# A change to a kernel

A Trainium2 kernel in raw Bass. Each change is traced through the code before it is run; then its result is given, and at the end why.

## The inputs

From the reference program:

~~~python
D_MODEL = 1024
BATCH = 1
SEQ = 512
DEPTH = 2
DEC_BATCH = 8
DEC_SEQ = 1
PAST_LEN = 512
PAGE_SIZE = 128
N_EVEN = (DEPTH + 1) // 2
N_ODD = DEPTH // 2
POOL_WIDTH = D_MODEL // 2
POOL_WINDOWS = (2, 4, 8, 16)
POOL_GROUP = POOL_WIDTH // len(POOL_WINDOWS)
POOL_BUF = max(POOL_WINDOWS) - 1
DIFF_HEADS = 4
DIFF_HALF = 64
DIFF_HEAD_DIM = 2 * DIFF_HALF
DIFF_WIDTH = DIFF_HEADS * DIFF_HEAD_DIM
Q_BLOCK = 128
EVEN_IN = POOL_WIDTH + 3 * DIFF_WIDTH
EVEN_MIX = POOL_WIDTH + DIFF_WIDTH
REL_BUCKETS = 32
REL_MAX_DIST = 128
GDN_HEADS = 8
GDN_DK = 128
GDN_DV = 128
GDN_CONV = 4
GDN_CHUNK = 64
GDN_QKV = GDN_HEADS * (2 * GDN_DK + GDN_DV)
ODD_IN = GDN_QKV + GDN_HEADS * GDN_DV + 2 * GDN_HEADS
D_FF = -(-8 * D_MODEL // (3 * 256)) * 256
EPS = 1e-6
kernel_name = 'hybrid_pool_diffattn_gdn_decode_step'
~~~

The reference program's inputs, by name, type and shape:

~~~text
x_prompt: float32 [1, 512, 1024]
x_sample: float32 [8, 1, 1024]
cache_k: float32 [40, 1, 128, 4, 128]
cache_v: float32 [40, 1, 128, 4, 128]
page_table: int32 [8, 4]
state_pool: float32 [1, 8, 15, 512]
state_conv: float32 [1, 8, 3, 3072]
state_delta: float32 [1, 8, 8, 128, 128]
norm_mix: float32 [2, 1024]
norm_ffn: float32 [2, 1024]
norm_final: float32 [1024]
rel_bias: float32 [32, 4]
w_in_even: float32 [1, 1024, 2048]
pool_w: float32 [1, 4, 128, 128]
pool_scale: float32 [1, 512]
lambda_q1: float32 [1, 64]
lambda_k1: float32 [1, 64]
lambda_q2: float32 [1, 64]
lambda_k2: float32 [1, 64]
subln_w: float32 [1, 128]
w_out_even: float32 [1, 1024, 1024]
w_in_odd: float32 [1, 1024, 4112]
conv_w: float32 [1, 4, 3072]
a_log: float32 [1, 8]
dt_bias: float32 [1, 8]
o_norm: float32 [1, 128]
w_out_odd: float32 [1, 1024, 1024]
w_gate_up: float32 [2, 1024, 5632]
w_down: float32 [2, 2816, 1024]
~~~

## The kernel

This version passes the check below. Parts that the changes do not touch are left out, as marked.

~~~python
import concourse.bass as bass
from concourse import mybir
from contextlib import ExitStack
D, SEQ, NDEC, PAST, PAGE = 1024, 512, 8, 512, 128
T = SEQ + NDEC
CH = T // 2
KD = D // 128
H0, HALF = 4, 64
PW = (2, 4, 8, 16)
DFF = 2816
KF = DFF // 128
HG = 8
OUT1_CALLS = (4, 5, 8, 10, 12, 15, 16)
NPG = PAST // PAGE
WS = 64.0
EPS = 1e-6
LAM0 = 0.2
NEG = -1e30
# ... lines 19 to 21 left out
UNIT = KF * 128
PHASES = (("in0", 8, 2, KD * 256), ("out0", 4, 2, KD * 256), ("gu0", 22, 2, KD * 256), ("dn0", 8, 1, UNIT),
          ("in1", 16, 2, KD * 256), ("out1", 4, 2, KD * 256), ("gu1", 22, 2, KD * 256), ("dn1", 8, 1, UNIT))
FIRST_UNIT, FIRST_TILE, WORDS = {}, {}, []
# ... lines 26 to 30 left out
UNITS = _u
# ... lines 32 to 40 left out
P_MIX, P_FFN, P_FIN, P_POOL, P_SUB, P_ONORM, P_N = 0, 16, 32, 40, 44, 45, 46
def hybrid_trunk(nc, xT, w_in0, w_out0, w_gu, w_dn, w_in1, w_out1, params, convw, wab, gates, cache_k, cache_v, pages,
# ... lines 43 to 46 left out
    MUL, ADD, SUB, MAX, MIN = ALU.mult, ALU.add, ALU.subtract, ALU.max, ALU.min
    ctx = ExitStack()
    with ctx:
        def sb(name, shape, dt=f32):
            return ctx.enter_context(nc.sbuf_tensor(name, shape, dt))
        def sem(name):
            return ctx.enter_context(nc.semaphore(name))
        hT = sb("hT", [128, KD, T])
# ... lines 55 to 59 left out
        rstd = sb("rstd", [128, T])
        sq = sb("sq", [128, 2, T])
        ssq = sb("ssq", [128, T])
        par = sb("par", [128, P_N])
        ident = sb("ident", [128, 128])
        ones = sb("ones", [128, 128])
        onesD = sb("onesD", [128, 128])
        onesH = sb("onesH", [128, 128])
        epsc = sb("epsc", [128, 3])
# ... lines 69 to 72 left out
        pm = [P[:, 2 * j:2 * j + 2, 0:CH] for j in range(2)]
        stat = P[:, 4:6, 0:CH]
# ... lines 75 to 149 left out
        gD, bD = (a2(64).rearrange("p (h b) -> p h b", h=HG) for _ in range(2))
# ... lines 151 to 165 left out
        fh = a1(KF * T, f16).rearrange("p (a t) -> p a t", t=T)
        fl = a1(KF * T, f16).rearrange("p (a t) -> p a t", t=T)
# ... lines 168 to 170 left out
        yf = arena[:, 2 * KF * T // 2:2 * KF * T // 2 + KD * T].rearrange("p (a t) -> p a t", t=T)
        scratch = nc.dram_tensor("bias_scratch", (4, 128 * SKEW), f32).ap()
        x_in, x2_in, c_in = sem("x_in"), sem("x2_in"), sem("c_in")
        kv_in = [sem(f"kv_in{i}") for i in range(NKV)]
        w_in = [sem(f"w_in{i}") for i in range(2)]
        consts = sem("consts")
        hi_ready, lo_ready = sem("hi_ready"), sem("lo_ready")
        mm_done, pm_free = sem("mm_done"), sem("pm_free")
        z_hi, z_lo, sq_ready, ssq_ready, stat_ready = (sem("z_hi"), sem("z_lo"),
                                                                sem("sq_ready"), sem("ssq_ready"), sem("stat_ready"))
# ... lines 181 to 187 stand in the diff
        vt_ps, vt_done = sem("vt_ps"), sem("vt_done")
        dq_ready, s_ready, s_read, nm_ready, exp_done, a_ready = (sem("dq_ready"), sem("s_ready"), sem("s_read"),
                                                                    sem("nm_ready"), sem("exp_done"), sem("a_ready"))
        at_ps, at_done, pv_done, o_evac = sem("at_ps"), sem("at_done"), sem("pv_done"), sem("o_evac")
        kv_used, dp_ready, comb_ready, ad_ps, ad_done = (sem("kv_used"), sem("dp_ready"),
                                                         sem("comb_ready"), sem("ad_ps"), sem("ad_done"))
        dec_o = sem("dec_o")
        d_ready, pool_ps, m_hi, m_lo = sem("d_ready"), sem("pool_ps"), sem("m_hi"), sem("m_lo")
        osq, ostat, oln, ors_ready, yn_ready = (sem("osq"), sem("ostat"), sem("oln"), sem("ors_ready"),
                                                sem("yn_ready"))
        dext = sem("dext")
        l1_in, l1_free, ab_split, ab_ps, ab_step, rows_ready, tok_ps, tok_done = (
            sem("l1_in"), sem("l1_free"), sem("ab_split"), sem("ab_ps"), sem("ab_step"), sem("rows_ready"),
            sem("tok_ps"), sem("tok_done"))
        conv_done, tail_done, convd_done, csilu = (sem("conv_done"), sem("tail_done"), sem("convd_done"),
                                                   sem("csilu"))
        nsq, nstat, nln, nrs, nq = sem("nsq"), sem("nstat"), sem("nln"), sem("nrs"), sem("nq")
        head_done = {e: sem(f"head_{e}") for e in HEAD_TILES}
        S = {n: head_done[e] for e, tiles in HEAD_TILES.items() for n in tiles}
# ... lines 207 to 211 left out
        st_in = [sem(f"st_in{i}") for i in range(2)]
        st_out = [sem(f"st_out{i}") for i in range(2)]
        dprep, kqs_ps, du, du_ps, krow_s, urow_s, um_s, outer_ps, sdec, snew, zsilu = (
            sem("dprep"), sem("kqs_ps"), sem("du"), sem("du_ps"), sem("krow_s"),
            sem("urow_s"), sem("um_s"), sem("outer_ps"), sem("sdec"), sem("snew"), sem("zsilu"))
        o1sq, o1stat, o1ln, o1rs, yo, yz, m1_hi, m1_lo = (sem("o1sq"), sem("o1stat"), sem("o1ln"), sem("o1rs"),
                                                          sem("yo"), sem("yz"), sem("m1_hi"), sem("m1_lo"))
# ... lines 219 to 221 left out
        def paired(ap):
            return ap.rearrange("p (c n) -> p c n", c=2)
        @block.sync
        def _(sp):
            def weights(src, u, j, index, words):
                if not isinstance(u, int) or u >= 2:
                    sp.wait_ge(hi_ready, u - 1)
                    sp.wait_ge(lo_ready, u - 1)
                sp.dma_start(stage[:, j, 0:words], src[index].rearrange("a p n -> (a p) n")
                             if not isinstance(index, int) else src[index]).then_inc(w_in[j], 16)
            def stream(src, name, skip=0, until=None):
                base = FIRST_UNIT[name]
                n, words = [(c, w) for a, c, _, w in PHASES if a == name][0]
                with sp.Fori(skip // 2, (until or n) // 2) as i:
                    for j in range(2):
                        weights(src, base + 2 * i + j, j, bass.ds(2 * i + j, 1), words)
            sp.dma_start(par[:, :], params).then_inc(x_in, 16)
            sp.dma_start(hT[:, 0:4, :], xT[:, 0:4, :]).then_inc(x_in, 16)
            weights(w_in0, 0, 0, 0, WORDS[0])
            sp.dma_start(hT[:, 4:8, :], xT[:, 4:8, :]).then_inc(x2_in, 16)
# ... lines 242 to 272 left out
            sp.wait_ge(pm_free, FIRST_TILE["out0"])
# ... lines 274 to 281 left out
            stream(w_gu[0], "gu0", until=8)
            sp.wait_ge(pm_free, FIRST_TILE["gu0"])
# ... lines 284 to 304 left out
                sp.dma_start(o_ds[h], dS[:, h % 2, :]).then_inc(st_out[h % 2], 16)
                if h + 2 < HG:
                    sp.wait_ge(st_out[h % 2], 16 * (h // 2 + 1))
                    sp.dma_start(dS[:, h % 2, :], delta_state[h + 2]).then_inc(st_in[h % 2], 16)
            sp.wait_ge(convd_done, 2 * HG)
            sp.dma_start(o_ct, tail).then_inc(outs, 16)
            sp.dma_start(o_cs, cext).then_inc(outs, 16)
            sp.wait_ge(*G("s", 4 * HG))
            sp.dma_start(o_dp, sall).then_inc(outs, 16)
# ... lines 314 to 324 stand in the diff
                sp.wait_ge(st_out[j], 16 * NDEC // 2)
        @block.gpsimd
        def _(pool):
            steps = [0]
            def link(ins):
                steps[0] += 1
                ins.then_inc(pool_step, 1)
                pool.wait_ge(pool_step, steps[0])
# ... lines 333 to 336 left out
            nc.gpsimd.memset(onesD[:, :], 1.0 / D)
            nc.gpsimd.memset(onesH[:, :], 1.0 / 128)
            nc.gpsimd.memset(epsc[:, 0:1], EPS * WS * WS)
            nc.gpsimd.memset(epsc[:, 1:2], EPS)
            nc.gpsimd.memset(epsc[:, 2:3], EPS * 128)
            nc.gpsimd.memset(upad[:, :, 0:16], 0.0)
            nc.gpsimd.memset(qk2, 0.0)
            pool.nop().then_inc(consts, 1)
            pool.wait_ge(c_in, 16 * 8)
            for h in range(H0):
                link(nc.gpsimd.tensor_copy(tabB[0:33, h, :], tab[0:33, h:h + 1].to_broadcast([33, 128])))
            for m in range(2):
# ... lines 349 to 356 stand in the diff
                            pool.wait_ge(stat_ready, b)
                        ins = nc.gpsimd.tensor_copy(ssq[:, :], sq[:, 0, :])
                    else:
                        ins = nc.gpsimd.tensor_tensor(ssq[:, :], ssq[:, :], sq[:, k % 2, :], ADD)
                    ins.then_inc(ssq_ready, 1)
                    pool.wait_ge(ssq_ready, KD * b + k + 1)
            sum_squares(0)
            pool.wait_ge(strip_out, 16)
# ... lines 365 to 367 left out
            pool.wait_ge(pm_free, 4)
            for g, w in enumerate(PW):
                src = upad[:, g, 0:16 + SEQ]
                for l in range(g + 1):
                    s, lo = 1 << l, (2 << l) - 1
                    dst = win[:, l % 2, :]
                    link(nc.gpsimd.tensor_tensor(dst[:, lo:], src[:, lo:], src[:, lo - s:16 + SEQ - s], ADD))
# ... lines 375 to 387 left out
            sum_squares(1)
            def ffn_up(layer):
                name = f"gu{layer}"
                def body(i):
                    t = FIRST_TILE[name] + 4 * i
                    f = 2 * (11 * layer + i)
                    for j in range(2):
                        pool.wait_ge(silu_done, f + j + 1)
                        pool.wait_ge(pm_free, t + 2 + j + 1)
                        nc.gpsimd.tensor_tensor(gu[:, j, :], gt[:, j, :], ut[:, j, :], MUL).then_inc(prod_done, 1)
                    for j in range(2):
                        pool.wait_ge(f_hi, f + j + 1)
                        nc.gpsimd.tensor_tensor(fl[:, bass.ds(2 * i + j, 1), :], gu[:, j:j + 1, :],
                                                fh[:, bass.ds(2 * i + j, 1), :], SUB).then_inc(f_lo, 1)
# ... lines 402 to 405 left out
            sum_squares(2)
            pool.wait_ge(pm_free, FIRST_TILE["in1"])
# ... lines 408 to 410 left out
            def tail_of(h, kind):
                pool.wait_ge(pm_free, FIRST_TILE["in1"] + 4 * h + kind + 1)
                nc.gpsimd.tensor_copy(tail[:, 8 * kind + h, :], pre[:, (3 * h + kind) % 2, SEQ:SEQ + 11]
                                      ).then_inc(tail_done, 1)
            def decode_conv(h, kinds):
# ... lines 416 to 420 left out
                for i in range(4):
                    wt = cw[:, i, a].unsqueeze(2).to_broadcast([128, n, NDEC])
                    link(nc.gpsimd.tensor_tensor(dst if i == 0 else ctmp[:, 0:n, :], cext[:, a, :, i], wt, MUL))
                    if i > 0:
                        link(nc.gpsimd.tensor_tensor(dst, dst, ctmp[:, 0:n, :], ADD))
                pool.nop().then_inc(convd_done, 1)
            def square(h, kind):
# ... lines 428 to 431 left out
                nc.gpsimd.tensor_tensor(sq[:, kind, :], x, x, MUL).then_inc(nsq, 1)
# ... lines 433 to 494 left out
                    select_head(p)
                    tail_of(p, 2)
                    square(p, 0)
                    square(p, 1)
                    decode_conv(p, (2,))
                    normalize(p, 0)
                    normalize(p, 1)
            gate_out(HG - 1)
# ... lines 503 to 513 stand in the diff
                act.wait_ge(w_in[j], 16)
                nc.scalar.activation(wh[:, j, 0:words], stage[:, j, 0:words], ACT.Copy, scale=WS).then_inc(hi_ready, 1)
            def next_split(name, i, j):
                base, per = FIRST_UNIT[name], [p for a, _, p, _ in PHASES if a == name][0]
                if isinstance(i, int) and base + 2 * i + j + 2 >= UNITS:
                    return
                words = WORDS[base + 2 * i + j + 2] if isinstance(i, int) else WORDS[base + j + 2]
                act.wait_ge(w_in[j], 16 * (base // 2 + i + 2))
                act.wait_ge(mm_done, FIRST_TILE[name] + per * (2 * i + j + 1))
                nc.scalar.activation(wh[:, j, 0:words], stage[:, j, 0:words], ACT.Copy, scale=WS).then_inc(hi_ready, 1)
            def square_tile(b, k):
                if KD * b + k >= 2:
                    act.wait_ge(ssq_ready, KD * b + k - 1)
                nc.scalar.activation(sq[:, k % 2, :], hT[:, k, :], ACT.Square).then_inc(sq_ready, 1)
            def norm_tile(b, k, name):
                act.wait_ge(pm_free, FIRST_TILE[name] + k + 1)
                if b < 4:
                    nc.scalar.activation(zh[:, k, :], hT[:, k, :], ACT.Copy,
                                         scale=par[:, NORM[b] + k:NORM[b] + k + 1]).then_inc(z_hi, 1)
                else:
                    nc.scalar.activation(yf[:, k, :], hT[:, k, :], ACT.Copy, scale=par[:, P_FIN + k:P_FIN + k + 1]
                                         ).then_inc(z_hi, 1)
                square_tile(b, k)
            def norm_factor(b):
                act.wait_ge(stat_ready, b + 1)
                c = epsc[:, 0:1] if b < 4 else epsc[:, 1:2]
                nc.scalar.activation(paired(rstd[:, :]), stat, ACT.Ln, scale=WS * WS if b < 4 else 1.0, bias=c
                                     ).then_inc(ln_done, 1)
                act.wait_ge(ln_done, b + 1)
                nc.scalar.activation(rstd[:, :], rstd[:, :], ACT.Exp, scale=-0.5).then_inc(rstd_ready, 1)
            act.preload_act_table_set("natural_log_exp_and_others")
            for half in range(2):
                act.wait_ge(*((x_in, 32) if half == 0 else (x2_in, 16)))
                for k in range(4 * half, 4 * half + 4):
                    nc.scalar.activation(zh[:, k, :], hT[:, k, :], ACT.Copy, scale=par[:, NORM[0] + k:NORM[0] + k + 1]
                                         ).then_inc(z_hi, 1)
                if half == 0:
# ... lines 551 to 558 left out
            next_split("in0", 0, 0)
            for h in range(H0):
                act.wait_ge(strip_ps, h + 1)
                nc.scalar.activation(strips[:, h, :].rearrange("p (c n) -> p c n", c=2),
                                     P[:, 6:8, 0:NB // 2] if h % 2 == 0 else P[:, 4:6, 0:NB // 2], ACT.Copy
                                     ).then_inc(strip_ready, 1)
            act.wait_ge(lam_ps, 1)
            nc.scalar.activation(lame, P[:, 6, 0:2], ACT.Exp).then_inc(act_step, 1)
            next_split("in0", 0, 1)
            for i in range(1, 4):
                for j in range(2):
                    if i + j < 4:
                        next_split("in0", i, j)
            for c in range(4):
                act.wait_ge(vt_ps, c + 1)
                nc.scalar.activation(vtok[:, c, :], P[:, 4 + c, :], ACT.Copy).then_inc(vt_done, 1)
            next_split("in0", 3, 1)
            for s in range(16):
# ... lines 577 to 579 left out
                for m in range(2):
                    nc.scalar.activation(pr[:, m, 0:w], pr[:, m, 0:w], ACT.Exp, bias=nm[:, m:m + 1],
# ... lines 582 to 585 left out
                nc.scalar.activation(aT[:, 0:w], P[:, 6, 0:w], ACT.Copy).then_inc(at_done, 1)
                if qt == 3:
                    act.wait_ge(pv_done, s + 1)
                    nc.scalar.activation(oT[:, h, 0:SEQ], P[:, 7, :], ACT.Copy).then_inc(o_evac, 1)
                if s == 8:
                    act.wait_ge(dp_ready, 1)
                    nc.scalar.activation(td[0:64, :], td[0:64, :], ACT.Exp, bias=tsm[0:64, 1:2],
                                         accum_out=tsm[0:64, 2:3]).then_inc(act_step, 1)
                if s == 10:
                    act.wait_ge(ad_ps, 1)
                    act.wait_ge(consts, 3)
                    nc.scalar.activation(aD, P[:, 0, 128:160], ACT.Copy)
                    for g in range(NPG):
                        v = apad[:, g * 256:(g + 1) * 256]
                        for h1 in range(H0):
                            ins = nc.scalar.activation(v[:, h1:h1 + 36 * 7 + 1:36], P[:, 0, g * 32 + h1:g * 32 + 32:4],
                                                       ACT.Copy)
                    ins.then_inc(ad_done, 1)
                if qt == 2:
                    g = h
                    act.wait_ge(pool_ps, g + 1)
                    nc.scalar.activation(paired(mh[:, g, :]), P[:, 2:4, 0:CH], ACT.Copy,
                                         scale=par[:, P_POOL + g:P_POOL + g + 1]).then_inc(m_hi, 1)
            act.wait_ge(kv_used, 2 * NDEC)
            nc.scalar.activation(td[0:32, 0:512], P[0:32, 1, :], ACT.Copy).then_inc(ad_done, 1)
            def mix_hi(h):
                act.wait_ge(yn_ready, h + 1)
                nc.scalar.activation(mh[:, 4 + h, :], yn[h % 2], ACT.Copy).then_inc(m_hi, 1)
            act.wait_ge(dec_o, 1)
            for h in range(H0):
                if h >= 2:
                    act.wait_ge(ostat, h - 1)
                nc.scalar.activation(sq[:, h % 2, :], oT[:, h, :], ACT.Square).then_inc(osq, 1)
            for h in range(H0):
# ... lines 620 to 622 left out
                nc.scalar.activation(paired(ors[h % 2]), P[:, 4 + 2 * (h % 2):6 + 2 * (h % 2), 0:CH], ACT.Ln,
                                     bias=epsc[:, 1:2]).then_inc(oln, 1)
                act.wait_ge(oln, h + 1)
                nc.scalar.activation(ors[h % 2], ors[h % 2], ACT.Exp, scale=-0.5).then_inc(ors_ready, 1)
# ... lines 627 to 629 left out
            def project_out(name, b):
                for i in range(2 if name[:3] == "out" else 4):
                    for j in range(2):
                        for k in ((4 * i + 2 * j, 4 * i + 2 * j + 1) if name[:3] == "out" else (2 * i + j,)):
                            norm_tile(b, k, name)
                        next_split(name, i, j)
                norm_factor(b)
            def ffn_up(layer):
                name = f"gu{layer}"
                act.preload_act_table(ACT.Silu)
                def body(i):
                    t = FIRST_TILE[name] + 4 * i
                    f = 2 * (11 * layer + i)
                    for j in range(2):
                        act.wait_ge(pm_free, t + j + 1)
# ... lines 645 to 655 left out
            project_out("out0", 1)
            ffn_up(0)
            project_out("dn0", 2)
            act.wait_ge(l1_in, 16 * 5)
            nc.scalar.activation(wabh.rearrange("p k n -> p (k n)"), wabf, ACT.Copy, scale=WS).then_inc(ab_split, 1)
            nc.scalar.activation(gate[0:8, 2:3], gate[0:8, 0:1], ACT.Exp).then_inc(ab_step, 1)
            act.wait_ge(ab_step, 2)
            nc.scalar.activation(rowt[32:40, 1, :], rowt[32:40, 0, :], ACT.Exp, scale=-1.0)
            nc.scalar.activation(rowt[0:8, 1, :], rowt[0:8, 1, :], ACT.Exp).then_inc(ab_step, 1)
            act.wait_ge(ab_step, 3)
            nc.scalar.activation(rowt[0:8, 1, :], rowt[0:8, 1, :], ACT.Ln, bias=ones[0:8, 0:1]).then_inc(ab_step, 1)
            def norm_l2(h, kind):
# ... lines 668 to 671 left out
                nc.scalar.activation(paired(rs2[:, kind, :]), stat, ACT.Ln, scale=128.0 if kind == 0 else 1.0,
                                     bias=epsc[:, 2:3] if kind == 0 else epsc[:, 1:2]).then_inc(nln, 1)
                act.wait_ge(nln, m + 1)
                nc.scalar.activation(rs2[:, kind, :], rs2[:, kind, :], ACT.Exp, scale=-0.5).then_inc(nrs, 1)
# ... lines 676 to 681 left out
            def silu_vz(h):
                act.wait_ge(pm_free, FIRST_TILE["in1"] + 4 * h + 4)
# ... lines 684 to 687 left out
            def head_square(h):
# ... lines 689 to 692 left out
                nc.scalar.activation(ssq[:, :], oh1[:, h % 2, :], ACT.Square).then_inc(o1sq, 1)
            def head_factor(h):
# ... lines 695 to 697 left out
                nc.scalar.activation(paired(ors1), stat, ACT.Ln, bias=epsc[:, 1:2]).then_inc(o1ln, 1)
                act.wait_ge(o1ln, h + 1)
                nc.scalar.activation(ors1, ors1, ACT.Exp, scale=-0.5).then_inc(o1rs, 1)
            def head_hi(h):
                act.wait_ge(yz, h + 1)
                nc.scalar.activation(mh1[:, h, :], yn1, ACT.Copy).then_inc(m1_hi, 1)
            next_split("in1", 0, 0)
# ... lines 705 to 710 left out
            nc.scalar.activation(tokm, P[:, 6, 0:160].rearrange("p (c n) -> p c n", c=4), ACT.Copy
                                 ).then_inc(tok_done, 1)
            def evac(dst, bank, ready, name, h):
                act.wait_ge(*G(ready, h + 1))
                nc.scalar.activation(dst, P[:, bank, :], ACT.Copy).then_inc(S[name], 1)
            for h in range(HG):
                p, n = h + 1, h - 1
                act.wait_ge(*G("gb_ps", h + 1))
                nc.scalar.activation(gamB, P[:, 2, :], ACT.Exp).then_inc(S["gam"], 1)
                nc.scalar.activation(gD[:, h, :], P[:, 7, 0:8], ACT.Exp).then_inc(S["gd"], 1)
# ... lines 721 to 723 left out
                nc.scalar.activation(et, et, ACT.Exp).then_inc(S["et"], 1)
                nc.scalar.activation(kd4, d4, ACT.Exp).then_inc(S["kd4"], 1)
                act.preload_act_table(ACT.Silu)
                next_split("in1", h, 1)
# ... lines 728 to 732 left out
                for c in range(4):
                    ins = nc.scalar.activation(Kd[:, c * 128:(c + 1) * 128], P[:, 7, c * 128:(c + 1) * 128], ACT.Copy,
                                               scale=kd4[:, c:c + 1])
# ... lines 736 to 741 left out
                for c in range(4):
                    ins = nc.scalar.activation(bV[:, c * 128:(c + 1) * 128], P[:, 5, c * 128:(c + 1) * 128], ACT.Copy,
                                               scale=tokm[:, c, 32 + h:33 + h])
# ... lines 745 to 748 left out
                for l in range(3):
                    act.wait_ge(*G("x_ps", 3 * h + l + 1))
                    nc.scalar.activation(dt2_x, P[:, 5, :], ACT.Copy).then_inc(S["x"], 1)
                    if l == 0:
# ... lines 753 to 755 left out
                        nc.scalar.activation(krow[0:8, :], P[0:8, 4, 32:160], ACT.Copy).then_inc(krow_s, 1)
                    if l == 1:
                        act.wait_ge(du_ps, h + 1)
                        nc.scalar.activation(urow[0:8, :], P[0:8, 4, 160:288], ACT.Copy).then_inc(urow_s, 1)
                if p < HG:
                    next_split("in1", p, 0)
# ... lines 762 to 766 left out
                    norm_l2(p, 0)
                act.wait_ge(*G("o_ps", h + 1))
                if h >= 2:
                    act.wait_ge(yo, h - 1)
                nc.scalar.activation(oh1[:, h % 2, 0:SEQ], P[:, 7, :], ACT.Copy).then_inc(S["o"], 1)
                if p < HG:
                    norm_l2(p, 1)
                head_square(h)
            head_factor(HG - 1)
# ... lines 776 to 782 stand in the diff
            def link(ins):
                steps[0] += 1
                ins.then_inc(dve_step, 1)
                dve.wait_ge(dve_step, steps[0])
            def split_lo(u, j, words):
                dve.wait_ge(hi_ready, u + 1)
                nc.vector.scalar_tensor_tensor(out=wl[:, j, 0:words], in0=stage[:, j, 0:words], scalar=WS,
                                               in1=wh[:, j, 0:words], op0=MUL, op1=SUB).then_inc(lo_ready, 1)
            def next_split(name, i, j):
                base = FIRST_UNIT[name]
                if isinstance(i, int) and base + 2 * i + j + 2 >= UNITS:
                    return
                words = WORDS[base + 2 * i + j + 2] if isinstance(i, int) else WORDS[base + j + 2]
                split_lo(base + 2 * i + j + 2, j, words)
            def norm_lo(b, k):
                dve.wait_ge(z_hi, KD * b + k + 1)
                nc.vector.scalar_tensor_tensor(out=zl[:, k, :], in0=hT[:, k, :],
                                               scalar=par[:, NORM[b] + k:NORM[b] + k + 1], in1=zh[:, k, :],
# ... lines 801 to 809 left out
            dve.wait_ge(rstd_ready, 1)
            for u in range(8):
                for j in range(2):
                    t = 2 * u + j
                    dve.wait_ge(mm_done, t + 1)
                    if t < 4:
                        nc.vector.tensor_tensor(paired(upad[:, t, 16:]), pm[j], paired(rstd[:, :]), MUL
                                                ).then_inc(pm_free, 1)
                    else:
                        nc.vector.scalar_tensor_tensor(out=paired(qkv[:, t - 4, :]), in0=pm[j],
                                                       scalar=HALF ** -0.5 if t < 8 else 1.0,
                                                       in1=paired(rstd[:, :]), op0=MUL, op1=MUL).then_inc(pm_free, 1)
                if u < 7:
                    next_split("in0", u // 2, u % 2)
                if u == 2:
                    dve.wait_ge(act_step, 1)
                    nc.vector.scalar_tensor_tensor(out=nlam, in0=lame[:, 1:2], scalar=-LAM0, in1=lame[:, 0:1],
                                                   op0=ADD, op1=SUB).then_inc(lam_ready, 1)
                if u == 1:
                    dve.wait_ge(pm_free, 4)
                    link(nc.vector.tensor_copy(ext[:, :, :, 15], upad[:, :, 16 + SEQ:]))
                    for g, w in enumerate(PW):
                        ins = nc.vector.tensor_reduce(out=extsum[:, g, :], in_=ext[:, g, :, 16 - w:], axis=AX.X, op=ADD)
                    link(ins)
                    dve.nop().then_inc(dext, 1)
                if u == 5:
                    dve.wait_ge(pm_free, 8)
                    dve.wait_ge(consts, 2)
                    for m in range(2):
                        part = slice(64 * m, 64 * m + 64)
                        for half in range(2):
                            for b in range(4):
                                at = 264 * b + 32 * half + m
                                nc.vector.tensor_copy(qpad[half][part, at:at + 66 * 3 + 1:66],
                                                      qkv[part, 0:4, SEQ + 4 * half + b])
            dve.wait_ge(x_in, 32)
            link(nc.vector.tensor_scalar(subw, par[:, P_SUB:P_SUB + 1], 1 - LAM0, None, MUL))
            dve.wait_ge(pm_free, 16)
# ... lines 848 to 854 left out
            next_split("in0", 3, 1)
            def decode_softmax(s):
# ... lines 857 to 862 left out
                elif s == 9:
                    link(nc.vector.scalar_tensor_tensor(out=tsm[0:64, 3:4], in0=sel[0:64, 1:2], scalar=nlam[0:64, :],
                                                        in1=sel[0:64, 0:1], op0=MUL, op1=ADD))
# ... lines 866 to 872 left out
            for s in range(16):
# ... lines 874 to 877 left out
                for m in range(2):
                    dve.wait_ge(s_ready, 2 * s + m + 1)
                    nc.vector.tensor_tensor_reduce(out=pr[:, m, 0:w], in0=P[:, 4 + m, 0:w], in1=biasT[:, h, 512 - w:],
                                                   scale=1.0, scalar=NEG, op0=ADD, op1=MAX,
# ... lines 882 to 889 left out
                nc.vector.scalar_tensor_tensor(out=am[:, 0:w], in0=pr[:, 0, 0:w], scalar=rl[:, 0:1],
                                               in1=pr[:, 1, 0:w], op0=MUL, op1=ADD).then_inc(a_ready, 1)
                decode_softmax(s)
                if qt == 3:
                    g = h
                    dve.wait_ge(m_hi, g + 1)
                    nc.vector.scalar_tensor_tensor(out=paired(ml[:, g, :]), in0=P[:, 2:4, 0:CH],
                                                   scalar=par[:, P_POOL + g:P_POOL + g + 1], in1=paired(mh[:, g, :]),
# ... lines 898 to 919 left out
            def project_out(name, b):
                pairs = name[:3] == "out"
                for i in range(2 if pairs else 4):
                    for j in range(2):
                        ks = (4 * i + 2 * j, 4 * i + 2 * j + 1) if pairs else (2 * i + j,)
                        for n, k in enumerate(ks):
                            slot = n if pairs else j
                            dve.wait_ge(mm_done, FIRST_TILE[name] + k + 1)
                            nc.vector.scalar_tensor_tensor(out=paired(hT[:, k, :]), in0=pm[slot], scalar=1 / WS,
                                                           in1=paired(hT[:, k, :]), op0=MUL, op1=ADD
                                                           ).then_inc(pm_free, 1)
                        if b < 4:
                            for k in ks:
                                norm_lo(b, k)
                        next_split(name, i, j)
            def ffn_up(layer, b):
                name = f"gu{layer}"
                dve.wait_ge(rstd_ready, b + 1)
                def body(i):
                    t = FIRST_TILE[name] + 4 * i
                    f = 2 * (11 * layer + i)
                    for part, dst in enumerate((gt, ut)):
                        for j in range(2):
                            dve.wait_ge(mm_done, t + 2 * part + j + 1)
                            if not isinstance(i, int) or i > 0:
                                dve.wait_ge(prod_done, f + j - 1)
                            nc.vector.tensor_tensor(paired(dst[:, j, :]), pm[j], paired(rstd[:, :]), MUL
                                                    ).then_inc(pm_free, 1)
# ... lines 948 to 955 left out
            def leave(h, kind):
                t = FIRST_TILE["in1"] + 4 * h + kind
                acc = pm[kind % 2] if h == 0 else pm[0]
                dve.wait_ge(mm_done, t + 1)
# ... lines 960 to 968 left out
                nc.vector.tensor_tensor(paired(dst), acc, paired(rstd[:, :]), MUL).then_inc(pm_free, 1)
# ... lines 970 to 974 left out
            dve.wait_ge(rstd_ready, 3)
# ... lines 976 to 981 left out
            def convolve(h, kind, i):
                a, e = 8 * kind + h, 3 * h + kind
                x, c = pre[:, e % 2, :], qkvc[:, h % 2, kind, 0:SEQ]
                if i == 0:
                    dve.wait_ge(pm_free, FIRST_TILE["in1"] + 4 * h + kind + 1)
# ... lines 987 to 1008 left out
            def split_quarter(u, j, c):
                q = slice(c * UQ, (c + 1) * UQ)
                dve.wait_ge(hi_ready, u + 1)
                ins = nc.vector.scalar_tensor_tensor(out=wl[:, j, q], in0=stage[:, j, q], scalar=WS,
                                                     in1=wh[:, j, q], op0=MUL, op1=SUB)
                if c == 3:
                    ins.then_inc(lo_ready, 1)
# ... lines 1016 to 1019 left out
            def add(dst, bank, src, ready, name, count, op=ADD):
                dve.wait_ge(*G(ready, count))
                if op == ADD:
                    nc.vector.tensor_tensor(dst, P[:, bank, :], src, ADD).then_inc(S[name], 1)
                else:
                    nc.vector.tensor_tensor(dst, src, P[:, bank, :], SUB).then_inc(S[name], 1)
            def head_scale(h):
# ... lines 1027 to 1029 left out
                nc.vector.scalar_tensor_tensor(out=yn1, in0=oh1[:, h % 2, :], scalar=par[:, P_ONORM:P_ONORM + 1],
                                               in1=ors1, op0=MUL, op1=MUL).then_inc(yo, 1)
            def decode_update(h):
# ... lines 1033 to 1042 left out
                nc.vector.tensor_tensor(oh1[:, h % 2, SEQ:], od, t8, ADD).then_inc(du, 1)
# ... lines 1044 to 1049 left out
            def decode_state(h):
# ... lines 1051 to 1053 left out
                nc.vector.tensor_tensor(v, P[:, 2:4, :], v, ADD).then_inc(snew, 1)
            dve.wait_ge(tok_done, 1)
            for h in range(HG):
# ... lines 1057 to 1084 left out
                nc.vector.scalar_tensor_tensor(out=four(ya), in0=four(ddt), scalar=-1.0,
                                               in1=ident[:, :].unsqueeze(1).to_broadcast([128, 4, 128]),
                                               op0=MUL, op1=ADD).then_inc(S["y1"], 1)
# ... lines 1088 to 1129 left out
                for c in range(4):
# ... lines 1131 to 1139 left out
                    else:
                        dve.wait_ge(*G("s", 4 * h + c))
                        nc.vector.scalar_tensor_tensor(out=dst, in0=sping[:, (c - 1) % 2, :],
                                                       scalar=gamB[:, c * 128 + 127:c * 128 + 128], in1=P[:, 3, cc],
                                                       op0=MUL, op1=ADD).then_inc(S["s"], 1)
                    if p < HG:
                        split_quarter(FIRST_UNIT["in1"] + 2 * p + 2, 0, c)
                if p < HG - 1:
                    leave(p, 3)
# ... lines 1149 to 1160 stand in the diff
                for k in range(nk) if ks is None else ks:
                    if ready is not None:
                        ready(k)
                    o = woff + k * stride
                    for w, x in ((wh, xh), (wh, xl), (wl, xh)):
                        for c in range(2):
                            mm = nc.tensor.matmul(pm[j][:, c, :], w[:, wslot, o:o + 128],
                                                  x[:, k, c * CH:(c + 1) * CH],
                                                  start=(k == 0 and w is wh and x is xh),
                                                  stop=(k == nk - 1 and w is wl))
                return mm
            def unit(name, i, j, xh, xl, ready=None, between=None):
                base, per, words = FIRST_UNIT[name], *[(p, w) for a, _, p, w in PHASES if a == name][0]
                pe.wait_ge(hi_ready, base + 2 * i + j + 1)
                pe.wait_ge(lo_ready, base + 2 * i + j + 1)
                nk = KF if per == 1 else KD
                for n in range(per):
                    slot = n if per == 2 else j
                    t = FIRST_TILE[name] + per * (2 * i + j) + n
                    if not isinstance(t, int) or t >= 2:
                        pe.wait_ge(pm_free, t - 1)
                    product(slot, j, 128 * n, xh, xl, nk, words // nk, ready=ready if n == 0 else None
# ... lines 1183 to 1190 stand in the diff
                with pe.Fori(max(first, 1), n) as i:
                    for j in range(2):
                        unit(name, i, j, xh, xl)
            def phase_in_two(name, xh, xl, early, done, mid, ready):
                base, t = FIRST_UNIT[name], FIRST_TILE[name]
                pe.wait_ge(hi_ready, base + 1)
                pe.wait_ge(lo_ready, base + 1)
                pe.wait_ge(pm_free, t - 1)
                if done < early:
                    product(0, 0, 0, xh, xl, KD, 256, range(done, early), ready)
                mid()
                pe.wait_ge(pm_free, t)
                product(1, 0, 128, xh, xl, KD, 256, range(early), ready)
                for n in range(2):
                    product(n, 0, 128 * n, xh, xl, KD, 256, range(early, KD), ready).then_inc(mm_done, 1)
                unit(name, 0, 1, xh, xl)
                phase(name, xh, xl, first=1)
# ... lines 1208 to 1211 left out
            def statistics(b):
                pe.wait_ge(ssq_ready, KD * (b + 1))
                if b > 0:
                    pe.wait_ge(rstd_ready, b)
                for c in range(2):
                    mm = nc.tensor.matmul(stat[:, c, :], onesD[:, :], ssq[:, c * CH:(c + 1) * CH], start=True, stop=True)
                mm.then_inc(stat_ready, 1)
            unit("in0", 0, 0, zh, zl, z_ready(0))
            pe.wait_ge(consts, 1)
            statistics(0)
            pe.wait_ge(tabB_ready, 1)
            pe.wait_ge(c_in, 16 * 8)
            for h in range(H0):
                if h == 1:
                    pe.wait_ge(rstd_ready, 1)
# ... lines 1227 to 1235 left out
            unit("in0", 0, 1, zh, zl)
            phase("in0", zh, zl, first=1)
            pe.wait_ge(pm_free, 16)
            pe.wait_ge(rstd_ready, 1)
# ... lines 1240 to 1293 left out
            for s in range(16):
# ... lines 1295 to 1304 left out
                if qt == 2:
# ... lines 1306 to 1308 left out
                    for c in range(2):
                        mm = nc.tensor.matmul(P[:, 2 + c, 0:CH], poolw[:, h, :], dT[:, c * CH:(c + 1) * CH],
# ... lines 1311 to 1344 left out
            def f_ready(layer):
                def wait(k):
                    pe.wait_ge(f_lo, KF * layer + k + 1)
                return wait
# ... lines 1349 to 1352 left out
            pe.wait_ge(rstd_ready, 3)
# ... lines 1354 to 1375 left out
            def project_part(h, part):
                kind, k = divmod(part, KD)
                u, n = 2 * h + kind // 2, kind % 2
                if k == 0:
                    pe.wait_ge(hi_ready, FIRST_UNIT["in1"] + u + 1)
                    pe.wait_ge(lo_ready, FIRST_UNIT["in1"] + u + 1)
                    pe.wait_ge(pm_free, FIRST_TILE["in1"] + 4 * h + kind)
# ... lines 1383 to 1387 left out
                if k == KD - 1:
                    mm.then_inc(mm_done, 1)
# ... lines 1390 to 1399 left out
            def ready(h, *names):
# ... lines 1401 to 1409 left out
            def output_part(k):
                if k == 0:
                    pe.wait_ge(hi_ready, FIRST_UNIT["out1"] + 1)
                    pe.wait_ge(lo_ready, FIRST_UNIT["out1"] + 1)
                    pe.wait_ge(pm_free, FIRST_TILE["out1"])
                pe.wait_ge(m1_lo, k + 1)
                product(0, 0, 0, mh1, ml1, KD, 256, (k,))
            pe.wait_ge(pm_free, FIRST_TILE["in1"] + 4)
            pe.wait_ge(tok_done, 1)
            for h in range(HG):
                q, k, v = (qkvc[:, h % 2, i, 0:SEQ] for i in range(3))
                done, calls = [0], [0]
                def fill(n):
                    first = 28 if h == HG - 1 else 0
                    last = 28 if h == HG - 2 else 32
                    for part in range(first + done[0], min(first + done[0] + n, last)):
# ... lines 1426 to 1431 left out
                ready(h, "selb")
                if h >= 1:
                    pe.wait_ge(*G("s", 4 * h))
                    ready(h - 1, "o")
# ... lines 1436 to 1448 left out
                ready(h, "kb")
                chunks(4, k, kbg_w, "kk_ps")
                ready(h, "gd", "bd")
                turn(7, k, "tk_ps")
                fill(3)
                ready(h, "nt")
                turn(6, nt_z, "n_ps")
                fill(2)
                ready(h, "kbg")
                turn(4, kbg_w, "tkb_ps")
                fill(1)
                ready(h, "d", "dt", "gam")
# ... lines 1461 to 1463 left out
                ready(h, "d2", "dt2", "nf", "kd")
                chunks(6, dt2_x, d2_8, "d4_ps")
                chunks(7, d2_8, dt2_x, "dt4_ps")
                ready(h, "y1")
                chunks(2, d2_8, ya, "y2_ps")
                ready(h, "at")
# ... lines 1470 to 1472 left out
                ready(h, "d4", "dt4", "y2", "kp")
# ... lines 1474 to 1476 left out
                ready(h, "d8", "y3")
# ... lines 1478 to 1486 left out
                ready(h, "bv")
# ... lines 1488 to 1514 left out
                for c in range(4):
                    cc = slice(c * 128, (c + 1) * 128)
                    s_prev = sping[:, (c - 1) % 2, :]
                    if c == 1:
                        ready(h, "w", "qd")
# ... lines 1520 to 1529 left out
                    nc.tensor.matmul(P[:, 3, cc], Kd[:, cc], ets_nf_u[:, cc], start=True, stop=True
                                     ).then_inc(S["ds_ps"], 1)
                    mm = nc.tensor.matmul(P[:, 7, cc], ets_nf_u[:, cc], At[:, cc], start=(c == 0), stop=True)
                    if c == 0:
                        fill(1)
                mm.then_inc(S["o_ps"], 1)
                fill(4)
            def out1_mid():
                pe.wait_ge(*G("s", 4 * HG))
# ... lines 1539 to 1546 stand in the diff
    import concourse.bacc as bacc
    from concourse.bass_utils import run_bass_kernel_spmd
    a = {k: np.asarray(v) for k, v in inputs.items()}
    f = np.float32
    def units(w, width):
        k, n = w.shape
        return np.ascontiguousarray(w.reshape(k // 128, 128, n // width, width).transpose(2, 1, 0, 3)
                                    ).reshape(n // width, 128, -1)
    def rows(v):
# ... lines 1556 to 1626 left out
~~~

## The check

Each version is built for the chip and then run in the instruction-level simulator with its race detector on. The run must end, and the outputs must be finite and agree with the reference within bounds. A version can fail by a data race, a semaphore race, a deadlock, NaN or inf, wrong values, a read of memory that it has not written, or a refusal by the build. The simulator fills memory that was never written with NaN and refuses most reads of bytes that still belong to an earlier tile. The race detector takes semaphore waits and drains, with what follows from them, as order. Queue order serves between TensorE's matmuls and transposes, except in the row-tile case below; on another engine it does not order a compute instruction's write after an earlier compute instruction's read, whatever the distance. It also counts as data races, when nothing orders them, two engines on one PSUM bank and 32-partition quadrant, reads included; two matmuls from different row tiles of one tiling mode into one bank and quadrant; and two Pool instructions in which different Q7 cores both read or both write the same 16 partitions, the cores being counted from each operand's start partition. A wait on an engine's compute instruction covers its earlier compute instructions. Most reads of SBUF or PSUM bytes last written under another tensor's name are refused, padding included.

## Change 1, to the kernel above

~~~diff
--- before.py
+++ after.py
@@ -181,7 +181,7 @@
         ln_done, rstd_ready = sem("ln_done"), sem("rstd_ready")
         silu_done, prod_done, f_hi, f_lo = sem("silu_done"), sem("prod_done"), sem("f_hi"), sem("f_lo")
         outs, dve_step, pool_step, act_step = sem("outs"), sem("dve_step"), sem("pool_step"), sem("act_step")
-        y_dve, y_pool = sem("y_dve"), sem("y_pool")
+        y_dve, h_half, sq_half, stat_half = sem("y_dve"), sem("h_half"), sem("sq_half"), sem("stat_half")
         tabB_ready, strip_ps, strip_ready, strip_out, bias_in = (sem("tabB_ready"), sem("strip_ps"),
                                                                  sem("strip_ready"), sem("strip_out"), sem("bias_in"))
         lam_pr, lam_ps, lam_ready = sem("lam_pr"), sem("lam_ps"), sem("lam_ready")
@@ -314,11 +314,8 @@
             stream(w_out1, "out1", skip=2)
             stream(w_gu[1], "gu1")
             stream(w_dn[1], "dn1")
-            for k in (0, 1, 3, 2, 4, 6, 5, 7):
-                if k % 3 == 2:
-                    sp.wait_ge(y_pool, k // 3 + 1)
-                else:
-                    sp.wait_ge(y_dve, 2 * (k // 3) + k % 3 + 1)
+            for k in range(KD):
+                sp.wait_ge(y_dve, KD + k + 1)
                 sp.dma_start(o_y[:, k, :], yf[:, k, :]).then_inc(outs, 16)
             sp.wait_ge(outs, 16 * (7 + KD))
             for j in range(2):
@@ -349,8 +346,8 @@
                 link(nc.gpsimd.tensor_copy(tab64[0:33, :].rearrange("p (b h m) -> p b h m", b=NDEC, m=2)[:, :, :, m],
                                            tab[0:33, :].unsqueeze(1).to_broadcast([33, NDEC, H0])))
             pool.nop().then_inc(tabB_ready, 1)
-            def sum_squares(b):
-                for k in range(KD):
+            def sum_squares(b, n=KD):
+                for k in range(n):
                     pool.wait_ge(sq_ready, KD * b + k + 1)
                     if k == 0:
                         if b > 0:
@@ -503,11 +500,7 @@
             gate_lo(HG - 1)
             sum_squares(3)
             ffn_up(1)
-            sum_squares(4)
-            pool.wait_ge(rstd_ready, 5)
-            pool.wait_ge(z_hi, 5 * KD)
-            for k in range(2, KD, 3):
-                nc.gpsimd.tensor_tensor(yf[:, k, :], yf[:, k, :], rstd[:, :], MUL).then_inc(y_pool, 1)
+            sum_squares(4, KD - 1)
         @block.scalar
         def _(act):
             def split_hi(u, j, words):
@@ -776,7 +769,25 @@
             head_hi(HG - 1)
             project_out("out1", 3)
             ffn_up(1)
-            project_out("dn1", 4)
+            name = "dn1"
+            for i in range(4):
+                for j in range(2):
+                    if 2 * i + j < KD - 1:
+                        norm_tile(4, 2 * i + j, name)
+                    next_split(name, i, j)
+            act.wait_ge(ssq_ready, 4 * KD + 6)
+            for c in range(2):
+                act.wait_ge(h_half, c + 1)
+                nc.scalar.activation(sq[:, 1, c * CH:(c + 1) * CH], hT[:, KD - 1, c * CH:(c + 1) * CH], ACT.Square
+                                     ).then_inc(sq_half, 1)
+            nc.scalar.activation(yf[:, KD - 1, :], hT[:, KD - 1, :], ACT.Copy, scale=par[:, P_FIN + KD - 1:P_FIN + KD]
+                                 ).then_inc(z_hi, 1)
+            for c in range(2):
+                half = rstd[:, c * CH:(c + 1) * CH]
+                act.wait_ge(stat_half, c + 1)
+                nc.scalar.activation(half, stat[:, c, :], ACT.Ln, bias=epsc[:, 1:2]).then_inc(ln_done, 1)
+                act.wait_ge(ln_done, 4 + c + 1)
+                nc.scalar.activation(half, half, ACT.Exp, scale=-0.5).then_inc(rstd_ready, 1)
         @block.vector
         def _(dve):
             steps = [0]
@@ -1149,12 +1160,28 @@
             head_scale(HG - 1)
             project_out("out1", 3)
             ffn_up(1, 3)
-            project_out("dn1", 4)
-            dve.wait_ge(rstd_ready, 5)
+            name = "dn1"
+            for i in range(4):
+                for j in range(2):
+                    k = 2 * i + j
+                    dve.wait_ge(mm_done, FIRST_TILE[name] + k + 1)
+                    if k < KD - 1:
+                        nc.vector.scalar_tensor_tensor(out=paired(hT[:, k, :]), in0=pm[j], scalar=1 / WS,
+                                                       in1=paired(hT[:, k, :]), op0=MUL, op1=ADD).then_inc(pm_free, 1)
+                    next_split(name, i, j)
+            for c in range(2):
+                half = hT[:, KD - 1, c * CH:(c + 1) * CH]
+                nc.vector.scalar_tensor_tensor(out=half, in0=pm[1][:, c, :], scalar=1 / WS, in1=half, op0=MUL, op1=ADD
+                                               ).then_inc(h_half, 1)
             dve.wait_ge(z_hi, 5 * KD)
-            for k in range(KD):
-                if k % 3 < 2:
-                    nc.vector.tensor_tensor(yf[:, k, :], yf[:, k, :], rstd[:, :], MUL).then_inc(y_dve, 1)
+            for c in range(2):
+                dve.wait_ge(rstd_ready, 4 + c + 1)
+                if c == 0:
+                    for k in range(KD):
+                        nc.vector.tensor_tensor(yf[:, k, 0:CH], yf[:, k, 0:CH], rstd[:, 0:CH], MUL).then_inc(y_dve, 1)
+                else:
+                    for k in range(KD):
+                        nc.vector.tensor_tensor(yf[:, k, CH:T], yf[:, k, CH:T], rstd[:, CH:T], MUL).then_inc(y_dve, 1)
         @block.tensor
         def _(pe):
             def product(j, wslot, woff, xh, xl, nk, stride, ks=None, ready=None):
@@ -1183,8 +1210,8 @@
                             ).then_inc(mm_done, 1)
                     if n == 0 and between is not None:
                         between()
-            def phase(name, xh, xl, ready=None, between=None, first=0):
-                n = [c for a, c, _, _ in PHASES if a == name][0] // 2
+            def phase(name, xh, xl, ready=None, between=None, first=0, until=None):
+                n = until or [c for a, c, _, _ in PHASES if a == name][0] // 2
                 if first == 0:
                     unit(name, 0, 0, xh, xl, ready, between)
                     unit(name, 0, 1, xh, xl)
@@ -1539,8 +1566,21 @@
                 stat_head(HG - 1)
             phase_in_two("out1", mh1, ml1, HG - 1, len(OUT1_CALLS), out1_mid, lambda k: pe.wait_ge(m1_lo, k + 1))
             phase("gu1", zh, zl, z_ready(3), lambda: statistics(3))
-            phase("dn1", fh, fl, f_ready(1))
-            statistics(4)
+            phase("dn1", fh, fl, f_ready(1), until=3)
+            unit("dn1", 3, 0, fh, fl)
+            pe.wait_ge(hi_ready, UNITS)
+            pe.wait_ge(lo_ready, UNITS)
+            pe.wait_ge(pm_free, FIRST_TILE["dn1"] + KD - 2)
+            product(1, 1, 0, fh, fl, KF, 128, range(18))
+            pe.wait_ge(ssq_ready, 4 * KD + 7)
+            pe.wait_ge(rstd_ready, 4)
+            for c in range(2):
+                nc.tensor.matmul(stat[:, c, :], onesD[:, :], ssq[:, c * CH:(c + 1) * CH], start=True, stop=False)
+            product(1, 1, 0, fh, fl, KF, 128, range(18, KF)).then_inc(mm_done, 1)
+            for c in range(2):
+                pe.wait_ge(sq_half, c + 1)
+                nc.tensor.matmul(stat[:, c, :], onesD[:, :], sq[:, 1, c * CH:(c + 1) * CH], start=False, stop=True
+                                 ).then_inc(stat_half, 1)
 NORM = (P_MIX, P_FFN, P_MIX + 8, P_FFN + 8)
 def kernel(**inputs):
     import numpy as np
~~~

### Trace

1. Hunks in order.
 - Semaphores: `y_pool` goes; `h_half`, `sq_half`, `stat_half` arrive.
 - SP: output stores wait `y_dve >= KD + k + 1`.
 - Pool: `sum_squares(b, n=KD)`, called as `(4, KD - 1)`; its final multiplies on `yf` go.
 - ACT: `project_out("dn1", 4)` is written out; tile 7 is squared by halves into `sq[:, 1]`, and Ln/Exp run by halves on `rstd`.
 - DVE: the same phase written out; tile 7 leaves by halves with `h_half`, and `yf` is scaled by halves with `y_dve`.
 - PE: `phase` gets `until`; the last dn1 unit is split at k = 18, with the statistic accumulated in banks 4 and 5 around it.

2. PE tile and unit counts. `until=3` gives n = 3: units (0,0) and (0,1), then Fori i = 1, 2, so tiles 0 to 5. `unit("dn1", 3, 0)` makes tile 6 in `pm[0]`. The hand-written tile 7 waits `hi_ready, UNITS`, which equals base + 2*3 + 1 + 1 = base + 8. Is its `pm_free` wait right? `unit` would wait t - 1 = FIRST + 6; the code has `FIRST_TILE["dn1"] + KD - 2` = FIRST + 6, the evacuation of tile 5, the previous owner of `pm[1]`. The counts agree.

3. Arguments of the split product. `product(1, 1, 0, fh, fl, KF, 128, range(18))`: slot 1, weight slot 1, stride 2816 // 22 = 128, as `unit` would pass. `start` falls at k = 0 and `stop` at k = 21 in the second call. Operands in `fh`/`fl` were already waited for by `f_ready(1)` in unit (0,0), which walks all 22 slices.

4. Could the interleaved statistic clear accumulation bits of tile 7? `pm[1]` is `P[:, 2:4, 0:CH]`, banks 2 and 3; `stat` is banks 4 and 5. The Trainium skill's PSUM page limits the clearing by a first matmul to the bank it writes (times its quadrants). The two `start=True` matmuls clear banks 4 and 5 only, and each later `start=False` matmul covers the same 260 columns and 128 partitions, so it adds. Each output is 1040 bytes, inside a 2 KiB bank.

5. Reuse of banks 4 and 5. The removed `statistics(4)` held waits `ssq_ready, 40` and `rstd_ready, 4`. The new code keeps `rstd_ready, 4`, after which ACT has finished reading the b = 3 statistic. The other becomes 4*8 + 7 = 39, the Pool's increment for k = 6. So `ssq` holds tiles 0 to 6, and the second matmul supplies tile 7 from `sq[:, 1]`. Sum complete.

6. Pool trips. k = 0 waits `sq_ready` 33 and `stat_ready` 4, supplied by `statistics(3)`; it copies `sq[:, 0]`. k = 3 waits 36 and adds `sq[:, 1]`. k = 6 waits 39, adds `sq[:, 0]`, raises `ssq_ready` to 39 and waits for it. ACT now supplies exactly seven `sq_ready` increments, 33 to 39.

7. ACT, tiles 0 to 6. k = 0 waits `pm_free` FIRST + 1 and `ssq_ready` 31. k = 6 waits FIRST + 7 and `ssq_ready` 37, so the Pool has read tile 4 out of `sq[:, 0]`. `next_split` for i = 2 handles units base + 6 and base + 7; for i = 3 it returns, as before.

8. Is `sq[:, 1]` free for tile 7? Its last reader is the Pool at k = 5, whose increment makes 38. ACT waits `ssq_ready, 4 * KD + 6` = 38. The Pool at k = 6 may still be reading, but from `sq[:, 0]`. That wait also places the earlier ACT write of tile 5 before the new one.

9. `hT` tile 7. DVE waits `mm_done` FIRST + 8, then writes columns 0:260 from bank 2 and 260:520 from bank 3, incrementing `h_half` to 1 and 2. ACT waits 1, then 2, before each Square. The following Copy of all 520 columns into `yf[:, 7]` comes after `h_half >= 2`. Could ACT's layer-earlier Square of `hT[:, 7]` still be reading? DVE's `ffn_up(1, 3)` waited `rstd_ready, 4`, raised after that Square on ACT, which closes it.

10. Does PE hang between the halves? `ssq_ready` 39 needs ACT tile 6, hence `pm_free` FIRST + 7, hence DVE's evacuation of tile 6, hence `mm_done` FIRST + 7 from unit (3,0), which PE issued earlier. DVE raises that `pm_free` before it waits for tile 7. Then PE's second product raises FIRST + 8 before PE waits for `sq_half`. ACT's Squares need only `h_half` and `ssq_ready` 38. No cycle.

11. Statistic halves. PE reads `sq[:, 1, 0:260]` after `sq_half >= 1` while ACT writes 260:520: disjoint bytes. `stat_half` 1 lets ACT read bank 4 while PE may write bank 5: different banks. DVE's reads of banks 2 and 3 meet no PE write, since PE has nothing left for them.

12. `rstd`. Is it overwritten under a reader? The last readers are DVE's gu1 multiplies, each raising `pm_free`; ACT's dn1 waits exceed those counts. `ln_done` stood at 4, so the waits are 5 and 6; Exp raises `rstd_ready` to 5 and 6. DVE waits 5 and reads columns 0:CH while ACT may write CH:T: disjoint. The bias `epsc[:, 1:2]` with default scale 1 matches `norm_factor(4)`.

13. `z_hi`: 32 + 7 + 1 = 40 = `5 * KD`, so DVE's wait is met only after all eight `yf` copies. This replaces the Pool's removed `z_hi` and `rstd_ready` waits, since DVE now scales every tile. Nothing needs a `pm_free` increment from tile 7 in the printed tail.

14. Stores. `y_dve` reaches 8 after the first halves and 9 + k after second half k. SP waits 9 + k before storing tile k; the count comes from DVE alone, and that wait covers the earlier first-half multiply. `outs` still gains eight times 16.

15. Operand rules and names. DVE's half instruction has one PSUM and one SBUF input, both [128, 260]; the new ACT and PE operands are fp32 tiles in their legal memories. `name` and `half` are rebound at block level, while nested helpers printed take `name` as a parameter or local. Two semaphores net are added; the full total cannot be formed from the printed lines.

16. Weighing: no fault was found. The riskiest new access is ACT's Square into `sq[:, 1]`, which the Pool reads at k = 5; `act.wait_ge(ssq_ready, 4 * KD + 6)` covers that read. Next is the open group in banks 4 and 5 across tile 7's matmuls, closed by the separate banks. The forecast is a pass.

Verdict before the run: it passes the check (chance of passing: 88 in 100).

### Result

The version passed the check.

## Why change 1 passed

A near version failed with a data race:

~~~text
RaceCondition: Single-core race (core 0)
READ(ssq) without proper synchronization with prior op WRITE(ssq) which is Pool instruction #471, but this READ is only synchronized with Pool instructions through #468.
Prior Instruction I-2275 :  PL TensorTensor wait:S[sq_ready]>=39 out=[dt.float32@ssq_set:[[520, 128], [1, 520]]] in=[dt.float32@ssq_set:[[520, 128], [1, 520]], dt.float32@sq_set:[[1040, 128], [1, 520]]] op=AluOpType.add  update:S[ssq_ready]++1
[cut]
~~~

From that version to this one:

~~~diff
--- before.py
+++ after.py
@@ -776,5 +776,5 @@
                         norm_tile(4, 2 * i + j, name)
                     next_split(name, i, j)
-            act.wait_ge(ssq_ready, 4 * KD - 2)
+            act.wait_ge(ssq_ready, 4 * KD + 6)
             for c in range(2):
                 act.wait_ge(h_half, c + 1)
@@ -1573,5 +1573,5 @@
             pe.wait_ge(pm_free, FIRST_TILE["dn1"] + KD - 2)
             product(1, 1, 0, fh, fl, KF, 128, range(18))
-            pe.wait_ge(ssq_ready, 5 * KD - 1 - KD)
+            pe.wait_ge(ssq_ready, 4 * KD + 7)
             pe.wait_ge(rstd_ready, 4)
             for c in range(2):
~~~

The place that could break most easily is PE's read of `ssq`, now made before tile 7 is summed. `pe.wait_ge(ssq_ready, 4 * KD + 7)` waits for 39. Since `ssq_ready` counts eight for each of four earlier norms, 39 means the Pool has finished its k = 6 add.

The near version waited `5 * KD - 1 - KD`, which is 31: an increment already made in the b = 3 norm. Its message names the unordered write as a Pool add with `wait:S[sq_ready]>=39` into `ssq`, exactly that k = 6 add. The reader is not named; likely it is PE's `onesD` matmul.

The other differing line guards `sq[:, 1]`. At 30 ACT's own wait adds nothing beyond the 37 that tile 6's Square already met, and 37 covers the Pool only through k = 4. The Pool reads tile 5 from `sq[:, 1]` at k = 5, which makes 38, and `4 * KD + 6` is 38. That second race was not what the message reported; it was not run alone.

The deciding rule comes from the check's text and the message: where one semaphore wait alone orders an access after another engine's, its value must cover the last write of the bytes it reads, or the last write or read of the bytes it overwrites. The semaphore is never cleared in the printed lines, so the base of 32 belongs in the count.

The trace in hindsight. The forecast was right. Step 5 decided it: it counted 39 as the k = 6 increment, and step 8 did the same with 38 for the reuse of `sq[:, 1]`. Step 16 ranked the `sq[:, 1]` write first, while the near run reported the `ssq` read, which step 5 had closed. The pass settles in the checker the doubts over the halves, banks 4 and 5 and the interleaved waits of steps 4, 10 and 11; the same on a chip was not run.

To carry over. When a reduction is cut short and its last term added elsewhere, recount each wait on the running semaphore from its base across all earlier uses, and match it to the exact last write of the sum and last read of the buffer being reused.
